# Query and key transposes for the three softmax head groups moved from TensorE to DMA transposes through `o_raw` regions

A Trainium2 kernel in Tile, reviewed for correctness before it was run.

## The reference

~~~python
import math
import jax, jax.numpy as jnp
from jax import lax
import numpy as np
D_MODEL = 2048
BATCH = 1
SEQ = 256
DEPTH = 1
HEAD_DIM = 128
H_A = 4
H_B = 6
H_C = 6
N_HEADS = H_A + H_B + H_C
H_SOFT = H_B + H_C
MIX_WIDTH = N_HEADS * HEAD_DIM
N_BRANCH = 3
D_FF = -(-(8 * D_MODEL) // (3 * 256)) * 256
Q_BLOCK = 128
MOBA_BLOCK = 256
MOBA_TOPK = 3
MOBA_Q_CHUNK = 32
DILATIONS = ((128, 1), (512, 4), (2048, 16))
BAND_BLOCK = 128
N_BUCKETS = 32
MAX_DISTANCE = 2048
RMS_EPS = 1e-6
NEG_INF = -1e30
kernel_name = 'hybrid_sb_moba_dilated_block'
def rmsnorm(x, g):
    xf = x.astype(jnp.float32)
    y = xf * lax.rsqrt(jnp.mean(xf * xf, axis=-1, keepdims=True) + RMS_EPS)
    return (y * g.astype(jnp.float32)).astype(x.dtype)
def t5_bucket(dist):
    max_exact = N_BUCKETS // 2
    d = jnp.maximum(dist, 0)
    df = jnp.maximum(d, 1).astype(jnp.float32)
    large = max_exact + (jnp.log(df / max_exact) / math.log(MAX_DISTANCE / max_exact)
                         * (N_BUCKETS - max_exact)).astype(jnp.int32)
    large = jnp.minimum(large, N_BUCKETS - 1)
    return jnp.where(d < max_exact, d, large)
def stick_breaking_attention(q, k, v):
    B, H, S, hd = q.shape
    scale = hd ** -0.5
    kpos = jnp.arange(S)
    def block(i):
        t0 = i * Q_BLOCK
        qb = lax.dynamic_slice_in_dim(q, t0, Q_BLOCK, axis=2)
        z = jnp.einsum('bhqd,bhkd->bhqk', qb, k).astype(jnp.float32) * scale
        qpos = t0 + jnp.arange(Q_BLOCK)
        past = kpos[None, :] < qpos[:, None]
        log_beta = jax.nn.log_sigmoid(z)
        log_1mb = jnp.where(past, jax.nn.log_sigmoid(-z), 0.0)
        after = lax.cumsum(log_1mb, axis=3, reverse=True) - log_1mb
        w = jnp.where(past, jnp.exp(log_beta + after), 0.0)
        return jnp.einsum('bhqk,bhkd->bhqd', w.astype(v.dtype), v)
    out = lax.map(block, jnp.arange(S // Q_BLOCK))
    return jnp.moveaxis(out, 0, 2).reshape(B, H, S, hd)
def moba_attention(q, k, v, bias_table):
    B, H, S, hd = q.shape
    nb = -(-S // MOBA_BLOCK)
    s_pad = nb * MOBA_BLOCK
    pad = ((0, 0), (0, 0), (0, s_pad - S), (0, 0))
    kp, vp = jnp.pad(k, pad), jnp.pad(v, pad)
    kblk = kp.reshape(B, H, nb, MOBA_BLOCK, hd)
    vblk = vp.reshape(B, H, nb, MOBA_BLOCK, hd)
    scale = hd ** -0.5
    bias_hb = bias_table.T.astype(jnp.float32)
    n_sel = min(MOBA_TOPK, nb - 1)
    own_blk = jnp.arange(S) // MOBA_BLOCK
    if n_sel > 0:
        kmean = jnp.mean(kblk, axis=3)
        gate = jnp.einsum('bhsd,bhnd->bhsn', q, kmean).astype(jnp.float32)
        fully_past = jnp.arange(nb)[None, :] < own_blk[:, None]
        gate = jnp.where(fully_past, gate, NEG_INF)
        _, sel = lax.top_k(gate, n_sel)
        sel_ok = sel < own_blk[:, None]
    b_idx = jnp.arange(B)[:, None, None, None]
    h_idx = jnp.arange(H)[None, :, None, None]
    in_blk = jnp.arange(MOBA_BLOCK)
    def chunk(i):
        t0 = i * MOBA_Q_CHUNK
        qc = lax.dynamic_slice_in_dim(q, t0, MOBA_Q_CHUNK, axis=2)
        tq = t0 + jnp.arange(MOBA_Q_CHUNK)
        b0 = (t0 // MOBA_BLOCK) * MOBA_BLOCK
        k_own = lax.dynamic_slice_in_dim(kp, b0, MOBA_BLOCK, axis=2)
        v_own = lax.dynamic_slice_in_dim(vp, b0, MOBA_BLOCK, axis=2)
        dist = tq[:, None] - (b0 + in_blk)[None, :]
        l_own = jnp.einsum('bhqd,bhkd->bhqk', qc, k_own).astype(jnp.float32) * scale
        l_own = jnp.where(dist >= 0, l_own + bias_hb[:, t5_bucket(dist)], NEG_INF)
        if n_sel == 0:
            p = jax.nn.softmax(l_own, axis=-1).astype(v.dtype)
            return jnp.einsum('bhqk,bhkd->bhqd', p, v_own)
        sc = lax.dynamic_slice_in_dim(sel, t0, MOBA_Q_CHUNK, axis=2)
        ok = lax.dynamic_slice_in_dim(sel_ok, t0, MOBA_Q_CHUNK, axis=2)
        k_sel = kblk[b_idx, h_idx, sc]
        v_sel = vblk[b_idx, h_idx, sc]
        dist_sel = tq[:, None, None] - (sc[..., None] * MOBA_BLOCK + in_blk)
        l_sel = jnp.einsum('bhqd,bhqnkd->bhqnk', qc, k_sel).astype(jnp.float32) * scale
        l_sel = l_sel + bias_hb[h_idx[..., None], t5_bucket(dist_sel)]
        n_past = n_sel * MOBA_BLOCK
        l_sel = jnp.where(ok[..., None], l_sel, NEG_INF).reshape(B, H, MOBA_Q_CHUNK, n_past)
        p = jax.nn.softmax(jnp.concatenate([l_sel, l_own], axis=-1), axis=-1).astype(v.dtype)
        o = jnp.einsum('bhqk,bhqkd->bhqd', p[..., :n_past],
                       v_sel.reshape(B, H, MOBA_Q_CHUNK, n_past, hd))
        return o + jnp.einsum('bhqk,bhkd->bhqd', p[..., n_past:], v_own)
    out = lax.map(chunk, jnp.arange(S // MOBA_Q_CHUNK))
    return jnp.moveaxis(out, 0, 2).reshape(B, H, S, hd)
def dilated_attention(q, k, v, bias_table):
    B, H, S, hd = q.shape
    scale = hd ** -0.5
    bb = BAND_BLOCK
    qi = jnp.arange(bb)[:, None]
    kj = jnp.arange(2 * bb)[None, :]
    delta = qi + bb - kj
    outs, lses = [], []
    for window, r in DILATIONS:
        span = window // r
        L = S // r
        nb = -(-L // bb)
        Lp = nb * bb
        def to_sub(t):
            t = t.reshape(B, H, L, r, hd).swapaxes(2, 3)
            return jnp.pad(t, ((0, 0), (0, 0), (0, 0), (0, Lp - L), (0, 0)))
        def band(t):
            t = jnp.pad(to_sub(t), ((0, 0), (0, 0), (0, 0), (bb, 0), (0, 0))).reshape(B, H, r, nb + 1, bb, hd)
            return jnp.concatenate([t[:, :, :, :-1], t[:, :, :, 1:]], axis=4)
        qs = to_sub(q).reshape(B, H, r, nb, bb, hd)
        kb, vb = band(k), band(v)
        key_idx = (jnp.arange(nb)[:, None, None] - 1) * bb + kj[None]
        mask = (delta >= 0) & (delta <= span) & (key_idx >= 0)
        bias = jnp.transpose(bias_table[t5_bucket(delta * r)], (2, 0, 1)).astype(jnp.float32)
        logits = jnp.einsum('bhrnqd,bhrnkd->bhrnqk', qs, kb).astype(jnp.float32) * scale
        logits = jnp.where(mask, logits + bias[:, None, None], NEG_INF)
        m = jnp.max(logits, axis=-1, keepdims=True)
        p = jnp.exp(logits - m)
        den = jnp.sum(p, axis=-1, keepdims=True)
        o = jnp.einsum('bhrnqk,bhrnkd->bhrnqd', (p / den).astype(v.dtype), vb)
        lse = (m + jnp.log(den))[..., 0]
        def from_sub(t):
            t = t.reshape((B, H, r, Lp) + t.shape[5:])[:, :, :, :L]
            return jnp.swapaxes(t, 2, 3).reshape((B, H, S) + t.shape[4:])
        outs.append(from_sub(o))
        lses.append(from_sub(lse))
    w = jax.nn.softmax(jnp.stack(lses, axis=0), axis=0)
    return jnp.einsum('gbhs,gbhsd->bhsd', w.astype(v.dtype), jnp.stack(outs, axis=0))
def hybrid_layer(x, g_mix, w_in, q_gain, k_gain, w_branch, w_out, g_ffn, w_gu, w_down, rel_bias):
    B, S, _ = x.shape
    h = rmsnorm(x, g_mix)
    proj = h @ w_in
    qkv = proj[..., :3 * MIX_WIDTH].reshape(B, S, 3, N_HEADS, HEAD_DIM)
    qkv = jnp.transpose(qkv, (2, 0, 3, 1, 4))
    q, k, v = qkv[0], qkv[1], qkv[2]
    gates = jax.nn.sigmoid(proj[..., 3 * MIX_WIDTH:].astype(jnp.float32)).astype(x.dtype)
    gates = gates.reshape(B, S, N_BRANCH, D_MODEL)
    o_a = stick_breaking_attention(q[:, :H_A], k[:, :H_A], v[:, :H_A])
    qn = rmsnorm(q[:, H_A:], q_gain[:, None, :])
    kn = rmsnorm(k[:, H_A:], k_gain[:, None, :])
    o_b = moba_attention(qn[:, :H_B], kn[:, :H_B], v[:, H_A:H_A + H_B], rel_bias[:, :H_B])
    o_c = dilated_attention(qn[:, H_B:], kn[:, H_B:], v[:, H_A + H_B:], rel_bias[:, H_B:])
    def flat(o):
        return jnp.transpose(o, (0, 2, 1, 3)).reshape(B, S, -1)
    ea, eb = H_A * HEAD_DIM, (H_A + H_B) * HEAD_DIM
    merged = (gates[:, :, 0] * (flat(o_a) @ w_branch[:ea])
              + gates[:, :, 1] * (flat(o_b) @ w_branch[ea:eb])
              + gates[:, :, 2] * (flat(o_c) @ w_branch[eb:]))
    x = x + merged @ w_out
    h2 = rmsnorm(x, g_ffn)
    gu = h2 @ w_gu
    x = x + (jax.nn.silu(gu[..., :D_FF]) * gu[..., D_FF:]) @ w_down
    return x
def setup_inputs(seed: int = 0) -> dict:
    key = jax.random.key(seed)
    ks = jax.random.split(key, 11)
    def nrm(k, shape, s):
        return jax.random.normal(k, shape, jnp.float32) * s
    return {
        'x': nrm(ks[0], (BATCH, SEQ, D_MODEL), 1.0),
        'g_mix': 1.0 + nrm(ks[1], (DEPTH, D_MODEL), 0.02),
        'w_in': nrm(ks[2], (DEPTH, D_MODEL, 3 * MIX_WIDTH + N_BRANCH * D_MODEL), D_MODEL ** -0.5),
        'q_gain': 1.0 + nrm(ks[3], (DEPTH, H_SOFT, HEAD_DIM), 0.02),
        'k_gain': 1.0 + nrm(ks[4], (DEPTH, H_SOFT, HEAD_DIM), 0.02),
        'w_branch': nrm(ks[5], (DEPTH, MIX_WIDTH, D_MODEL), (MIX_WIDTH / N_BRANCH) ** -0.5),
        'w_out': nrm(ks[6], (DEPTH, D_MODEL, D_MODEL), D_MODEL ** -0.5),
        'g_ffn': 1.0 + nrm(ks[7], (DEPTH, D_MODEL), 0.02),
        'w_gu': nrm(ks[8], (DEPTH, D_MODEL, 2 * D_FF), D_MODEL ** -0.5),
        'w_down': nrm(ks[9], (DEPTH, D_FF, D_MODEL), D_FF ** -0.5),
        'rel_bias': nrm(ks[10], (N_BUCKETS, H_SOFT), 0.5),
    }
def reference(x, g_mix, w_in, q_gain, k_gain, w_branch, w_out, g_ffn, w_gu, w_down, rel_bias):
    for l in range(DEPTH):
        x = hybrid_layer(x, g_mix[l], w_in[l], q_gain[l], k_gain[l], w_branch[l], w_out[l],
                         g_ffn[l], w_gu[l], w_down[l], rel_bias)
    return x
_drawn_inputs = setup_inputs
def setup_inputs(seed=0):
    import zlib
    import numpy as np
    out = dict(_drawn_inputs(seed))
    spreads = {}
    factors = {'g_mix': 5.4, 'q_gain': 8.0, 'k_gain': 8.0, 'g_ffn': 4.011}
    for name, (base, spread) in spreads.items():
        noise = np.random.default_rng([zlib.crc32(name.encode()), seed]).standard_normal(out[name].shape)
        drawn = base * np.exp(spread * noise) if base else spread * noise
        out[name] = __import__('jax').numpy.asarray(drawn.astype(out[name].dtype))
    for name, factor in factors.items():
        out[name] = (out[name] * factor).astype(out[name].dtype)
    return out
~~~

## The kernel before

This version passed the check below.

Parts that the change does not touch are left out, as marked.

~~~python
from contextlib import ExitStack
import numpy as np
import concourse.bass as bass
import concourse.tile as tile
from concourse import mybir
from concourse._compat import with_exitstack
F32 = mybir.dt.float32
F32R = mybir.dt.float32r
U16 = mybir.dt.uint16
AF = mybir.ActivationFunctionType
ALU = mybir.AluOpType
AX = mybir.AxisListType
PSUM = bass.MemoryType.PSUM
DRAM = bass.MemoryType.DRAM
P = 128
D = 2048
S = 256
NT = S // P
KT = D // P
HD = 128
H_A, H_B, H_C = 4, 6, 6
NH = H_A + H_B + H_C
H_SOFT = H_B + H_C
D_FF = 5632
NF = D_FF // P
NB = 512
EPS = 1e-6
SCALE = HD ** -0.5
N_BUCKETS = 32
MAX_DISTANCE = 2048
NEG = -1e30
NDIST = 3 * P
PAR_AT = (0, KT, 2 * KT, 2 * KT + H_SOFT, 2 * KT + 2 * H_SOFT)
NPAR = PAR_AT[-1]
def distance_tables():
# ... lines 36 to 46 left out
    extra = np.concatenate([np.tile(causal, (H_B, 1)), np.tile(dilated, (H_C, 1))])
    return onehot, extra.astype(np.float32)
@with_exitstack
def hybrid_block(ctx: ExitStack, tc: tile.TileContext, x, rel_bias, w_in, w_branch, w_out, w_gu, w_down, xT, gains,
# ... lines 51 to 54 left out
    consts = ctx.enter_context(tc.tile_pool(name="consts", bufs=1))
    small = ctx.enter_context(tc.tile_pool(name="small", bufs=2))
    acc = ctx.enter_context(tc.tile_pool(name="acc", bufs=2, space=PSUM))
    tr = ctx.enter_context(tc.tile_pool(name="tr", bufs=2, space=PSUM))
    pat = ExitStack()
    att = pat.enter_context(tc.tile_pool(name="att", bufs=1, space=PSUM))
    dram = ctx.enter_context(tc.tile_pool(name="dram", bufs=1, space=DRAM))
    consts.tile([P, 344], F32, name="fill")
    par = consts.tile([P, NPAR], F32, name="par")
    nc.scalar.dma_start(par, gains)
    g1, g2, q_gain, k_gain = (par[:, a:b] for a, b in zip(PAR_AT, PAR_AT[1:]))
    ident = consts.tile([P, P], F32, name="ident")
# ... lines 67 to 69 left out
    def pool(stack, name, side, bufs=1):
        return stack.enter_context(tc.tile_pool(name=name, bufs=bufs, side=side, reuse_waits="tile"))
    h2_stack, ph1, pm, pgx = ExitStack(), ExitStack(), ExitStack(), ExitStack()
    LINE = 512
    pool(ctx, "rim", "right").tile([P, (LINE - 32) // 4], F32, name="rim")
# ... lines 75 to 77 left out
    def half_kb(dt=F32):
        return scratch.tile([P, NB], dt, name="sc")
    turn = ["ps", "qs"]
    def banks():
        turn.reverse()
        return [acc.tile([P, NB], F32, name=turn[1]) for _ in range(2)]
    def fetch(dst, src):
        tc.keep_in_program_order(nc.sync.dma_start(dst, src))
    def split(hi, lo, src, pin=False):
# ... lines 87 to 89 left out
    def raw_weights(w, row0, c, col0):
        raw = wpool.tile([P, 2, NB], F32, name="w_raw", bufs=4)
# ... lines 92 to 101 left out
    def weights(w, row0, k0, nk, col0):
        for c in range(k0, nk, 2):
            raw = raw_weights(w, row0, c, col0)[0]
            hi = wpool.tile([P, 2, NB], F32R, name="w_hi")
            lo = wpool.tile([P, 2, NB], F32R, name="w_lo")
# ... lines 107 to 118 left out
    def finish_stages(queue):
        while queue:
            advance(queue)
    def project(acts, k0, w, row0, nk, col0, ps=None, done=0, last=1):
        ps = ps or banks()
        held = []
# ... lines 125 to 144 left out
    def rsqrt_mean(dst, ss, n, cols, engine=nc.vector):
        v = small.tile([P, cols], F32, name=f"rs_v{cols}")
        engine.tensor_scalar(v, ss, 1.0 / n, EPS, op0=ALU.mult, op1=ALU.add)
        y = small.tile([P, cols], F32, name=f"rs_y{cols}")
        nc.scalar.activation(y, v, AF.Ln)
        nc.scalar.activation(y, y, AF.Exp, scale=-0.5)
        t = small.tile([P, cols], F32, name=f"rs_t{cols}")
# ... lines 152 to 156 left out
    def transpose4(src):
        pt = tr.tile([P, 4, P], F32, name="tr")
# ... lines 159 to 161 left out
    class Columns:
        def __init__(self, pl, name, nk):
            self.hi, self.lo = (pl.tile([P, nk, S], F32R, name=f"{name}_{n}") for n in ("hi", "lo"))
# ... lines 165 to 177 left out
    SUM_AT = {3: (1, 0), 5: (1, 1), 6: (0, 0), 7: (0, 1)}
    class Sums:
# ... lines 180 to 184 left out
        def place(self, pl, c):
            self.s[c] = [pl.tile([P, 4, S], F32R, name=f"{self.name}_s{n}{c}") for n in ("hi", "lo")]
        def put_sums(self, c, t0, t1, whole=None):
            sums(t0, t1)
            if whole is not None:
# ... lines 190 to 198 left out
    class Chunks(Sums):
# ... lines 200 to 205 left out
        def place(self, pl, c):
            if c in self.wc:
                super().place(pl, c)
                self.t[c] = [[pl.tile(sh, F32R, name=f"{self.name}_{t}{n}{c}") for n in ("hi", "lo")]
                             for t, sh in enumerate(([P, 4, P], [P, 2, P]))]
            else:
                self.t[c] = [pl.tile([P, 4, S], F32R, name=f"{self.name}_{n}{c}") for n in ("hi", "lo")]
# ... lines 213 to 226 left out
    WC = (0, 1)
    def load(w, k, col0, pl=None, pin=False):
        raw = pl.tile([P, 2, NB], F32, name="g_raw", bufs=6 if pl is gx else 4) if pl else wpool.tile([P, 2, NB], F32, name="w_raw", bufs=4)
        (nc.sync.dma_start if w is w_down and not pin else fetch)(raw, w[k * P:(k + 2) * P, col0:col0 + NB].rearrange("(k p) n -> p k n", p=P))
        return raw
    def parts(src):
        hi = wpool.tile([P, 2, NB], F32R, name="w_hi")
        lo = wpool.tile([P, 2, NB], F32R, name="w_lo")
# ... lines 235 to 251 left out
    def begin_pair(acts, w, colA, colB, seed=False):
        b11, b12 = (quarter(acts, w, 0, col0) for col0 in (colA, colB))
        p11 = [parts(b) for b in b11]
        u = [gx.tile([P, 2, NB], F32, name="u") for _ in acts.wc]
# ... lines 256 to 263 left out
    def project_pair(acts, w, colA, colB, begun=None, nxt=None):
        cols = (colA, colB)
        X, Y = banks()
        Z, V = others()
        def form(ps, f, srcs, start, stop, split=False):
            for i, c in enumerate(acts.wc):
                wh, wl = srcs[i] if split else parts(srcs[i])
                for j in range(2):
                    product(ps, *acts.form(f, c, j), wh[:, j], wl[:, j], start and i + j == 0,
                            stop and i + j == len(acts.wc))
        def rest(n, k, p0, p1, start=False, stop=False, raw=None):
            wh, wl = parts(raw or load(w, k, cols[n]))
            for t, ps in ((1, p1), (0, p0)):
                for j in range(2):
                    product(ps, *acts.plain(t, k + j), wh[:, j], wl[:, j], bool(start and t == 1 and j == 0), stop and j == 1)
        ks = [k for c in range(KT // 4) if c not in acts.wc for k in (4 * c, 4 * c + 2)]
        p11, b12, u, b21, second, seed = begun or begin_pair(acts, w, colA, colB)
        form(X, 1, p11, True, True, True)
        if seed:
            nc.scalar.copy(Y, X)
            form(Z, 5, second, True, True, True)
            nc.scalar.copy(V, Z)
            form(Y, 2, b21, False, False)
        else:
# ... lines 288 to 298 left out
        rest(1, ks[2], Z, V)
        if w is not w_in:
            add_into(b12, b22)
        form(X, 7, b12, False, True)
# ... lines 303 to 318 left out
        for k in ks[2:]:
            rest(0, k, Y, X, stop=k == ks[-1])
        ahead = begin_pair(*nxt) if nxt else None
        c11 = Y
        if not seed:
# ... lines 324 to 326 left out
    def idle(n):
        nothing = tr.tile([P, NB], F32, name="tr")
        ones = nc.const_aps.tensor(1.0, [P, NB], mybir.dt.bfloat16)
        for _ in range(n):
            tc.keep_in_program_order(nc.tensor.matmul(nothing, ones[:, :P], ones, start=True, stop=True))
    x1 = dram.tile([NT, P, D], F32, name="x1")
    p1 = pool(ph1, "p1", "left")
    o_raw = p1.tile([P, NH, S], F32, name="o_raw")
    h = Columns(p1, "h", KT)
    hs = Both(p1, h, WC)
    pa = pool(pat, "pa", "left", 2)
    def load_x(c, queue):
# ... lines 339 to 341 left out
        return xc
    def squares(xc, dst, c):
        for t in range(NT):
            nc.scalar.activation(half_kb(), xc[t], AF.Square, accum_out=dst[:, t, c:c + 1])
    ss1 = small.tile([P, NT, 4], F32, name="ss1", bufs=1)
    rstd = small.tile([P, NT], F32, name="rstd", bufs=1)
    gq = consts.tile([P, H_SOFT], F32, name="gq")
    V0 = 2 * NH * HD
    G0 = 3 * NH * HD + D + NB
    ONE_BY_ONE, BOTH = 4, 8
    x_raw = o_raw
    def fetch_x(k, n):
        fetch(x_raw[:, k:k + n, :], xT[:, k:k + n, :])
    def pairs_of_rows(k, col):
        return w_in[k * P:(k + 2) * P, col:col + NB].rearrange("(k p) n -> p k n", p=P)
    RAW = {(k, col): wpool.tile([P, 2, NB], F32, name="w_raw", bufs=4) for k in range(0, ONE_BY_ONE, 2) for col in (V0, G0)}
    tc.keep_in_program_order(nc.scalar.preload_act_table_set("natural_log_exp_and_others"))
    for k in range(ONE_BY_ONE):
        for col in (V0, G0):
            if k and col == V0:
                fetch_x(k, 1)
            fetch(RAW[k - k % 2, col][:, k % 2], w_in[k * P:(k + 1) * P, col:col + NB])
            if k == 0 and col == V0:
                fetch_x(k, 1)
    fetch_x(ONE_BY_ONE, BOTH - ONE_BY_ONE)
# ... lines 367 to 374 left out
    def first_products(col, k, hi, lo):
        for n, w in ((0, hi), (1, hi), (0, lo)):
            for t in range(NT):
                out, cols = by_turns(first_banks[col][t], w[:, k % 2])
                nc.tensor.matmul(out, h.plain(t, k)[n], cols, start=k + n == 0 and w is hi, **how)
    with tc.manual_schedule(engines={mybir.EngineType.PE, mybir.EngineType.DVE, mybir.EngineType.Activation}):
        for k in range(ONE_BY_ONE):
            if k % 2 == 0:
                words = {col: [wpool.tile([P, 2, NB], F32R, name=n) for n in ("w_hi", "w_lo")] for col in (V0, G0)}
            if k:
                x_high(k)
            else:
                nc.vector.tensor_scalar(h.hi[:, 0, :], x_raw[:, 0, :], g1[:, :1], None, op0=ALU.mult)
            for col in (V0, G0):
                raw, (hi, lo) = RAW[k - k % 2, col][:, k % 2], words[col]
                nc.scalar.copy(hi[:, k % 2], raw)
                if col == V0:
                    x_low(k)
# ... lines 393 to 395 left out
    def rest_of_x():
        for k in range(BOTH, KT):
            x_high(k)
            tc.keep_in_program_order(x_low(k))
            if k % 2 == 0:
                rows.append(load_x(len(rows), fetch))
            if k in (12, 13, 15):
                squares(rows[(12, 13, 15).index(k)], ss1, (12, 13, 15).index(k))
            yield
    def first_norm():
# ... lines 406 to 408 left out
        sst = small.tile([P, NT], F32, name="sst", bufs=1)
# ... lines 410 to 413 left out
    for k in range(ONE_BY_ONE, BOTH, 2):
# ... lines 415 to 417 left out
        for col in (V0, G0):
            raw = wpool.tile([P, 2, NB], F32, name="w_raw", bufs=4)
            fetch(raw, pairs_of_rows(k, col))
            hi, lo = (wpool.tile([P, 2, NB], F32R, name=n) for n in ("w_hi", "w_lo"))
# ... lines 422 to 431 left out
    def sums_of_h():
        yield
        yield
        for c in WC:
            chunk = x_raw[:, 4 * c:4 * c + 4, :]
            tc.keep_in_program_order(nc.vector.tensor_mul(chunk, chunk, g1[:, 4 * c:4 * c + 4, None].to_broadcast([P, 4, S])))
            yield
            sums(*(chunk[:, :, t * P:(t + 1) * P] for t in range(NT)), True)
            yield
            split(*hs.s[c], chunk)
            yield
    stages.extend((*rest, first_norm()))
    slow_stages.append(sums_of_h())
    def keep_before(blk, fill=0.0):
        nc.gpsimd.affine_select(out=blk, in_=blk, compare_op=ALU.is_gt, fill=fill, base=0,
# ... lines 447 to 451 left out
    neg = pa.tile([P, 2 * P], F32R, name="neg", bufs=1)
    nc.scalar.copy(neg, signs[:, :2 * P])
    neg_after, neg_ones = neg[:, :P], neg[:, P:]
    vec = dram.tile([H_SOFT, NDIST], F32, name="vec")
    def parameters():
        tc.keep_in_program_order(nc.vector.tensor_mul(gq, q_gain, k_gain))
        tc.keep_in_program_order(nc.vector.tensor_scalar(gq, gq, SCALE, None, op0=ALU.mult))
        yield
        oh_sb, ex_sb, rb_sb = (half_kb() for _ in range(3))
# ... lines 461 to 466 left out
        pb = tr.tile([P, 4 * P], F32, name="tr")
        nc.scalar.copy(oh_r[:N_BUCKETS, :NDIST], oh_sb[:N_BUCKETS, :NDIST])
        hi, lo = (rb_r[:N_BUCKETS, n:n + H_SOFT] for n in (0, H_SOFT))
        split(hi, lo, rb_sb[:N_BUCKETS, :H_SOFT])
        for part in (hi, lo):
            nc.tensor.matmul(pb[:H_SOFT, :NDIST], part, oh_r[:N_BUCKETS, :NDIST], start=part is hi, stop=part is lo)
        nc.vector.tensor_add(ex_sb[:H_SOFT, :NDIST], ex_sb[:H_SOFT, :NDIST], pb[:H_SOFT, :NDIST])
        nc.gpsimd.dma_start(vec, ex_sb[:H_SOFT, :NDIST])
        yield
    stages.append(parameters())
    def backwards(a):
        return a[..., ::-1]
    W0, W1 = 2 * S, 2 * P
# ... lines 480 to 482 left out
    def finish(h0, po):
        nc.scalar.copy(o_raw[:, h0:h0 + 2, :], po)
    def stick_breaking(hl, qT, kT, v):
        z = att.tile([P, 2 * NB], F32, name="att")
# ... lines 487 to 492 left out
        l = pa.tile([P, n], F32, name="p", bufs=1)
# ... lines 494 to 496 left out
        sp = pa.tile([P, n], F32, name="pT", bufs=1)
        sp_hi = pa.tile([P, n], F32R, name="sp_hi", bufs=1)
        lo = half_kb(F32R), pa.tile([P, W1], F32R, name="sp_lo", bufs=1)
# ... lines 500 to 504 left out
        for blk in diag_blocks(lb):
            keep_before(blk, NEG)
        nc.scalar.copy(sp_hi, sp)
        for part, cols in zip(lo, (slice(0, W0), slice(W0, n))):
            nc.vector.tensor_sub(part, sp[:, cols], sp_hi[:, cols].bitcast(F32))
# ... lines 510 to 512 left out
        c = att.tile([P, 2 * NB], F32, name="att")
        late = c[:, 0:W0].rearrange("p (h q) -> p h q", h=2)[:, :, P:S]
        for i, (early, part) in enumerate(((sp_hi[:, 0:W0], sp_hi[:, W0:n]), lo)):
            nc.tensor.matmul(c[:, 0:W0], neg_after, early, start=not i, stop=False, skip_group_check=True)
            nc.tensor.matmul(late, neg_ones, part.rearrange("p (h q) -> p h q", h=2), start=False, stop=bool(i), skip_group_check=True)
# ... lines 518 to 523 left out
        po = tr.tile([P, 2, S], F32, name="tr")
        for i in range(2):
            cols = slice((hl + i) * HD, (hl + i + 1) * HD)
            nc.tensor.matmul(po[:, i, :], v[:, 0, cols], lb[:, i * S:(i + 1) * S], start=True, stop=False)
            nc.tensor.matmul(po[:, i, P:S], v[:, 1, cols], lb[:, W0 + i * P:W0 + (i + 1) * P],
                             start=False, stop=True)
        finish(hl, po)
    def softmax_pair(h0, hl, qT, kT, v, bias):
        s = att.tile([P, 2 * NB], F32, name="att")
# ... lines 533 to 538 left out
        p = pa.tile([P, n], F32, name="p", bufs=1)
        nc.vector.tensor_add(p[:, 0:W0].rearrange("p (h k) -> p h k", h=2),
                             s[:, 0:W0].rearrange("p (h k) -> p h k", h=2), bias)
        nc.vector.tensor_add(p[:, W0:n].rearrange("p (h k) -> p h k", h=2),
                             s[:, W0:n].rearrange("p (h k) -> p h k", h=2), bias[:, :, P:S])
        st = pa.tile([P, 3, 4], F32, name="sm_st")
        nc.vector.tensor_reduce(st[:, 0, 0:2], p[:, 0:W0].rearrange("p (h k) -> p h k", h=2), op=ALU.max,
                                axis=AX.X, negate=True)
        nc.vector.tensor_reduce(st[:, 0, 2:4], p[:, W0:n].rearrange("p (h k) -> p h k", h=2), op=ALU.max,
                                axis=AX.X, negate=True)
        spans = [slice(0, S), slice(S, W0), slice(W0, W0 + P), slice(W0 + P, n)]
        for j, sl in enumerate(spans):
            nc.scalar.activation(p[:, sl], p[:, sl], AF.Exp, bias=st[:, 0, j:j + 1], accum_out=st[:, 1, j:j + 1])
        nc.vector.reciprocal(st[:, 2, :], st[:, 1, :])
        for j, sl in enumerate(spans):
            nc.vector.tensor_scalar(p[:, sl], p[:, sl], st[:, 2, j:j + 1], None, op0=ALU.mult)
        for _ in range(5):
            yield
        pT2 = pa.tile([P, 6 * P], F32, name="pT", bufs=1)
        pTs = [pT2[:, :3 * P], pT2[:, 3 * P:]]
        for i in range(2):
            pt = tr.tile([P, 4 * P], F32, name="tr")
            nc.tensor.transpose(pt[:, 0:P], p[:, W0 + i * P:W0 + (i + 1) * P], ident)
            nc.tensor.transpose(pt[:, P:2 * P], p[:, i * S:i * S + P], ident)
            nc.tensor.transpose(pt[:, 2 * P:3 * P], p[:, i * S + P:(i + 1) * S], ident)
            nc.scalar.copy(pTs[i].rearrange("p (b q) -> p b q", b=3),
                           backwards(pt[:, :3 * P].rearrange("p (b q) -> p b q", b=3)))
            yield
        yield
        po = tr.tile([P, 2, S], F32, name="tr")
        for i in range(2):
            cols = slice((hl + i) * HD, (hl + i + 1) * HD)
            nc.tensor.matmul(po[:, i, :], v[:, 0, cols], pTs[i][:, 0:S], start=True, stop=False)
            nc.tensor.matmul(po[:, i, P:S], v[:, 1, cols], pTs[i][:, S:3 * P], start=False, stop=True)
        finish(h0, po)
    def turn_out(src, room):
        halves = room[:, NB:].bitcast(U16).rearrange("p (b n) -> p b n", b=2)
        tc.keep_in_program_order(nc.scalar.copy(halves, src.bitcast(U16).rearrange("p (n b) -> p b n", b=2)))
        turned = room[:, :NB].bitcast(U16).rearrange("p (k q) -> p k q", k=8)
        tc.keep_in_program_order(nc.scalar.dma_start_transpose(turned, halves.rearrange("p b n -> p (b n)")))
    def turn_in(room):
        words = room[:, NB:]
        turned = room[:, :NB].bitcast(U16).rearrange("p (b k q) -> p b k q", b=2, k=4)
        tc.keep_in_program_order(nc.scalar.copy(words.bitcast(U16).rearrange("p (k q b) -> p b k q", b=2, k=4), turned))
        return words.rearrange("p (k q) -> p k q", k=4)
    joined = []
    def rows_to_columns(g, sbs, dst):
        if g:
            ss = pa.tile([P, 4 * NT * 2], F32, name="ss", bufs=1)
            for i, sb in enumerate(sbs):
                junk = half_kb()
                for hd in range(4):
                    cols = slice(hd * HD, (hd + 1) * HD)
                    nc.scalar.activation(
                        junk[:, cols], sb[:, cols], AF.Square, accum_out=ss[:, 4 * i + hd:4 * i + hd + 1])
                yield
            rr = pa.tile([P, 4 * NT * 2], F32, name="rr", bufs=1)
            rsqrt_mean(rr, ss, HD, 4 * NT * 2)
            yield
        for i, sb in enumerate(sbs):
            if g:
                sb3 = sb.rearrange("p (h d) -> p h d", h=4)
                nc.vector.tensor_mul(sb3, sb3, rr[:, 4 * i:4 * i + 4, None].to_broadcast([P, 4, HD]))
                for _ in range(3):
                    yield
            j, t = divmod(i, NT)
            pt = transpose4(sb)
            d = dst[j][:, :, t * P:(t + 1) * P]
            if j == 0 and g:
                hs = 4 * g - H_A
                nc.vector.tensor_mul(d, backwards(pt), gq[:, hs:hs + 4, None].to_broadcast([P, 4, P]))
            else:
                nc.scalar.copy(d, pt)
            joined.append(j)
        yield
    def until_joined(g):
        while len(joined) < 4 * (g + 1):
            yield
    def attention(g, qT, kT, v):
        biases = []
        if g:
            for hl in (0, 2):
                bias = pa.tile([P, 2, S], F32, name="bias")
                nc.sync.dma_start(bias, bass.AP(tensor=vec.tensor, offset=vec.offset + (4 * g - H_A + hl) * NDIST,
                                                  ap=[[1, P], [NDIST, 2], [1, S]]))
                biases.append(bias)
        for hl in (0, 2):
            if g:
                yield from softmax_pair(4 * g + hl, hl, qT, kT, v, biases[hl // 2])
            else:
                yield from stick_breaking(hl, qT, kT, v)
            yield
    gate_mem = dram.tile([3, 4, NT, P, NB], F32, name="gate_mem")
    def opened(gt, src, t):
        return nc.scalar.activation(gt, src, AF.Sigmoid, scale=rstd[:, t:t + 1])
    def keep_gate(c, b, srcs):
        for t in reversed(range(NT)):
            gt = kept[c, b][t] if (c, b) in kept else half_kb()
            if (c, b) in unopened:
                nc.scalar.copy(gt, srcs[t])
            else:
                opened(gt, srcs[t], t)
            if (c, b) not in kept:
                nc.gpsimd.dma_start(gate_mem[b, c, t], gt)
    heads = {}
    def keep_v(g, ps):
        heads["v", g] = v = pa.tile([P, NT, NB], F32, name="v")
        def scaled():
            for t in range(NT):
                nc.scalar.activation(v[:, t, :], ps[t], AF.Copy, scale=rstd[:, t:t + 1])
            yield
        if g:
            finish_stages([scaled()])
        else:
            stages.append(scaled())
    def attend(g):
        slow_stages.append(until_joined(g))
        slow_stages.append(attention(g, *heads["qk", g], heads["v", g]))
        slow_stages.append(mark(g))
    done = []
    def mark(g):
        done.append(g)
        return
        yield
    def finish_heads(g):
        while g not in done:
            advance(slow_stages)
    def keep_qk(g, q0, q1, k0, k1):
        sbs = []
        if not g:
            q_scale = small.tile([P, NT], F32, name="sst", bufs=1)
            nc.gpsimd.tensor_scalar(q_scale, rstd, SCALE, None, op0=ALU.mult)
        for t, (src, own) in enumerate(((q0, True), (q1, False), (k0, True), (k1, True))):
            sb = src if own else half_kb()
            nc.scalar.activation(sb, src, AF.Copy, scale=(rstd if g or t >= NT else q_scale)[:, t % NT:t % NT + 1])
            sbs.append(sb)
        heads["qk", g] = qkT = [pa.tile([P, 4, S], F32, name=f"{n}T") for n in "qk"]
        if g:
            stages.append(rows_to_columns(g, sbs, qkT))
        else:
            slow_stages.append(rows_to_columns(g, sbs, qkT))
            slow_stages.append(attention(g, *qkT, heads["v", g]))
            slow_stages.append(mark(g))
    chunks = [(c, b) for c in range(4) for b in range(3)]
    chunks = chunks[4:] + chunks[:4]
    unopened = chunks[:2]
    rooms = [o_raw[:, k:k + 4, :].rearrange("p k q -> p (k q)") for k in range(0, NH, 4)]
    def keep_in(rooms, first, second):
        kept[first], kept[second] = ([room[:, n:n + NB] for room in rooms] for n in (0, NB))
    kept = {}
    keep_in(rooms[:2], (0, 0), (0, 1))
    units = [("v", 0), ("gate", chunks[0]), ("qk", 0), ("qk", 1), ("vv", (1, 2)), ("qk", 2), ("qk", 3),
             ("vg", (3, chunks[1]))]
    units += [("gates", chunks[i:i + 2]) for i in range(2, len(chunks), 2)]
    def gate_col(c, b):
        return 3 * NH * HD + b * D + c * NB
    def pair_of(kind, what):
        if kind == "qk":
            return hs, w_in, what * NB, NH * HD + what * NB
        if kind == "gates":
            return hs, w_in, gate_col(*what[0]), gate_col(*what[1])
        if kind == "vv":
            return hs, w_in, V0 + what[0] * NB, V0 + what[1] * NB
        if kind == "vg":
            return hs, w_in, V0 + what[0] * NB, gate_col(*what[1])
    def in_turn():
        turn.reverse()
        return [acc.tile([P, NB], F32, name=turn[1]) for _ in range(2)]
    def beside():
        return [acc2.tile([P, NB], F32, name=n) for n in "zv"]
    def split_o(k):
        split(o.hi[:, k:k + 4, :], o.lo[:, k:k + 4, :], o_raw[:, k:k + 4, :], True)
    others = in_turn
    ahead = None
    for (kind, what), after in zip(units, units[1:] + [(None, None)]):
        if kind == "gates" and what[0] == chunks[6]:
            finish_stages(slow_stages)
            pat.close()
            acc2 = ctx.enter_context(tc.tile_pool(name="acc2", bufs=1, space=PSUM))
            others = beside
            o = Columns(pool(ph1, "o", "left"), "o", NH)
            turned = pool(ph1, "rooms", "left", NT)
            rooms[2:2] = [turned.tile([P, 2 * NB], F32, name="room") for _ in range(NT)]
            keep_in(rooms[2:4], (1, 0), (0, 2))
            for i in range(NH // 8):
                at_split[split_count[0] + 10 * i + 8] = [lambda k=4 * i: split_o(k)]
        nxt = pair_of(*after)
        if kind in ("qk", "gates", "vv", "vg"):
            ps, ahead = project_pair(*pair_of(kind, what), ahead, nxt)
            if others is in_turn:
                turn.reverse()
        else:
            ps = project(h, 0, w_in, 0, KT, V0 + what * NB if kind == "v" else gate_col(*what),
                         *((first_banks[V0 if kind == "v" else G0], BOTH) if what in (0, chunks[0]) else ()))
            ahead = begin_pair(*nxt) if nxt else None
        if kind != "v":
            finish_stages(stages)
        if kind == "v":
            keep_v(what, ps)
        elif kind == "vv":
            finish_heads(0)
            for i, g in enumerate(what):
                keep_v(g, ps[NT * i:NT * (i + 1)])
            attend(1)
# ... lines 743 to 760 left out
    LAST_H = 2
    def to_m(c, srcs, rooms, out_at, in_at):
        n = split_count[0]
        for t in range(NT):
            behind(n + out_at[t], turn_out, srcs[t], rooms[t])
            behind(n + in_at[t], lambda t: m.put(c, t, turn_in(rooms[t]), True), t)
    def take_gate(gt, src):
        gt.append(half_kb())
        fetch(gt[-1], src)
    behind(split_count[0] + 1, split_o, 8)
    behind(split_count[0] + 3, split_o, 12)
    ahead_gates = {}
    for c in range(4):
        turning = [rooms[(NT * c + t) % len(rooms)] for t in range(NT)]
        ms = [room[:, :NB] for room in turning]
        for b, (k0, nk) in enumerate(((0, H_A), (H_A, H_B), (H_A + H_B, H_C))):
            gt = ahead_gates.pop((c, b), None) or list(kept.get((c, b), ()))
            for t in range(NT):
                if (c, b) in unopened:
                    behind(split_count[0] + 1 + t, lambda t, gt: tc.keep_in_program_order(opened(gt[t], gt[t], t)), t, gt)
                elif not gt:
                    behind(split_count[0] + 1 + t, take_gate, gt, gate_mem[b, c, t])
# ... lines 783 to 793 left out
        if c == unopened[-1][0]:
            tc.keep_in_program_order(nc.scalar.preload_act_table_set("natural_log_exp_and_others"))
        to_m(c, ms, turning, *(((4, 7), (10, 12)) if c < 3 else ((4, 5), (6, 6))))
    def out_of_rows(src, rooms, pl, name, bufs):
        rooms.append(pl.tile([P, 2, NB], F32, name=name, bufs=bufs).rearrange("p k n -> p (k n)"))
        turn_out(src, rooms[-1])
    def into_h(c, t, rooms):
        words = turn_in(rooms[t])
        nc.vector.tensor_mul(words, words, g2[:, 4 * c:4 * c + 4, None].to_broadcast([P, 4, P]))
        h2.put(c, t, words)
    def next_h(c, xc):
        n, rooms = split_count[0], []
        out_at, in_at = ((4, 8), (11, 14)) if c < 1 else ((4, 7), (9, 11))
        for t in range(NT):
            behind(n + out_at[t], lambda t: out_of_rows(xc[t], rooms, gx, "g_raw", 6), t)
            behind(n + in_at[t], into_h, c, t, rooms)
        if c in WC:
            behind(n + in_at[1] + 1, lambda: h2.put_sums(c, *[r[:, NB:].rearrange("p (k q) -> p k q", k=4) for r in rooms]))
    def next_h_now(c, xc):
        for _ in range(4 - c):
            yield
        for t in range(NT):
            pt = transpose4(xc[t])
            hs = half_kb().rearrange("p (k q) -> p k q", k=4)
            nc.vector.tensor_mul(hs, pt, g2[:, 4 * c:4 * c + 4, None].to_broadcast([P, 4, P]))
            h2.put(c, t, hs)
            yield
    ss2 = small.tile([P, NT, 4], F32, name="ss2", bufs=1)
    def keep_x1(c, ps, xc):
        for t in range(NT):
            nc.vector.tensor_add(xc[t], ps[t], xc[t])
            behind(split_count[0] + (6, 9)[t], lambda t: tc.keep_in_program_order(
                nc.scalar.dma_start(x1[t, :, c * NB:(c + 1) * NB], xc[t])), t)
        squares(xc, ss2, c)
        if c < LAST_H:
            next_h(c, xc)
        else:
            stages.append(next_h_now(c, xc))
    for c in range(4):
        xc = [half_kb() for _ in range(NT)]
# ... lines 834 to 836 left out
        if c == 0:
            ph1.close()
            pe = pool(ctx, "pe", "left")
            WD = (4, 6, 8)
            ORDER = [0, 1, 2, 4, 3, 6, 5, 8, 7, 9, 10]
            EARLY = 3
            a = Chunks(None, "a", NF // 4, WD, False)
            for e in ORDER[:EARLY]:
                a.place(pe, e)
            h2 = Chunks(pool(h2_stack, "h2p", "left"), "h", KT // 4, WC)
            gx = pool(h2_stack, "gx2", "left", 2)
# ... lines 848 to 853 left out
    rstd2 = small.tile([P, NT], F32, name="rstd2", bufs=1)
    def second_norm():
        sst2 = small.tile([P, NT], F32, name="sst2", bufs=1)
        nc.vector.tensor_reduce(sst2, ss2, op=ALU.add, axis=AX.X)
        rsqrt_mean(rstd2, sst2, D, NT, nc.gpsimd)
        for _ in range(8):
            yield
        tc.keep_in_program_order(nc.scalar.preload_act_table_set("silu_and_others"))
        yield
    stages.append(second_norm())
    a_mem = dram.tile([NF // 4, P, 4, S], F32, name="a_mem")
    PAIR = 22
    def into_a(c, t, rooms):
        words = turn_in(rooms[t])
        if c < EARLY:
            behind(split_count[0] + (7, 10)[t], a.put, c, t, words, True)
        else:
            tc.keep_in_program_order(nc.scalar.dma_start(a_mem[c, :, :, t * P:(t + 1) * P], words))
    def to_a(c, srcs, out_at, in_at, room):
        n, rooms = split_count[0], []
        for t in range(NT):
            behind(n + out_at[t], lambda t: out_of_rows(srcs[t], rooms, *room(t)), t)
            behind(n + in_at[t], into_a, c, t, rooms)
    for c in range(D_FF // NB):
        nxt = (h2, w_gu, (c + 1) * NB, D_FF + (c + 1) * NB, True) if c + 1 < D_FF // NB else None
        (g0, g1_, u0, u1), ahead = project_pair(h2, w_gu, c * NB, D_FF + c * NB, ahead, nxt)
        sg = [half_kb() for _ in range(NT)]
        for t, (g, u) in enumerate(((g0, u0), (g1_, u1))):
            nc.scalar.activation(sg[t], g, AF.Silu, scale=rstd2[:, t:t + 1])
            nc.vector.scalar_tensor_tensor(sg[t], u, rstd2[:, t:t + 1], sg[t], op0=ALU.mult, op1=ALU.mult)
# ... lines 884 to 887 left out
        else:
            behind(split_count[0] + 3, lambda: a.place(pd, c))
            for t in range(NT):
                behind(split_count[0] + 3 + t, lambda t: a.put(c, t, transpose4(sg[t])), t)
    def fetch_a(c):
        raw = pr.tile([P, 2, NB], F32, name="a_raw", bufs=2).rearrange("p k (j q) -> p (k j) q", j=2)
        nc.sync.dma_start(raw, a_mem[c])
        return raw
    def take_a(pl, c, raw):
        a.place(pl, c)
        if c in WD:
            t0, t1 = (raw[:, :, t * P:(t + 1) * P] for t in range(NT))
# ... lines 900 to 906 left out
    def take_rest():
        cs = ORDER[EARLY:-1]
        raws = [fetch_a(c) for c in cs[:2]]
        for i, (c, steps) in enumerate(zip(cs, (4, 6, 5, 6, 6, 6, 7, 7))):
            for _ in range(steps):
                yield
            take_a(pd, c, raws.pop(0))
            if i + 2 < len(cs):
                raws.append(fetch_a(cs[i + 2]))
    stages.append(take_rest())
    def more_sums(cs, rooms):
        raws = []
        for c in cs:
            raws.append(pr.tile([P, 2, NB], F32, name="a_raw", bufs=2).rearrange("p k (j q) -> p (k j) q", j=2))
            nc.gpsimd.dma_start(raws[-1], a_mem[c])
        yield
        for c, raw, e in zip(cs, raws, rooms):
            a.s[c] = [pe.tile([P, 4, S], F32R, name=f"a_{n}{e}") for n in ("hi", "lo")]
            a.put_sums(c, *(raw[:, :, t * P:(t + 1) * P] for t in range(NT)), raw)
            yield
    def down_pair(c0, mine, spare, queues, more=(), pace=(6, 1)):
# ... lines 928 to 939 left out
        x1_back = take_x1()
        def into(ps, lhs, wh, wl, last=False):
            for j in range(2):
                product(ps, *lhs(j), wh[:, j], wl[:, j], id(ps) not in begun, last and j == 1)
                begun.add(id(ps))
        def rest(c, n, kh, last=False):
            k = 4 * c + 2 * kh
            wh, wl = parts(load(w_down, k, c0 + n * NB))
            for t in range(NT):
                into(own[t, n], lambda j: a.plain(t, k + j), wh, wl, last)
        def form(ps, f, c, src, last=False):
            wh, wl = parts(src)
            into(ps, lambda j: a.form(f, c, j), wh, wl, last)
        def seven(c, f1, f5, f6, f7, last):
            def quarter(kh, n, pin=False):
                return load(w_down, 4 * c + 2 * kh, c0 + n * NB, gd, pin and c0 == 0 and c == by_seven[0])
            b11 = quarter(0, 0)
            form(f1, 1, c, b11, last)
            yield
            b12 = quarter(0, 1)
            u = gd.tile([P, 2, NB], F32, name="u", bufs=1)
            tc.keep_in_program_order(nc.vector.tensor_add(u, b11, b12))
            form(f5, 5, c, u, last)
            yield
# ... lines 964 to 998 left out
        plain = [(c, n, kh) for c in ORDER if c not in by_seven for kh in range(2) for n in range(2)]
        for i, at in enumerate(plain[:-4]):
            rest(*at)
            if i >= 4 * len(more):
# ... lines 1003 to 1023 left out
    def elsewhere():
        return [acc2.tile([P, NB], F32, name=n) for n in "zv"] + [tr.tile([P, NB], F32, name="tr") for _ in range(2)]
    down_pair(0, in_acc, elsewhere, (nc.scalar, nc.gpsimd))
    down_pair(2 * NB, elsewhere, in_acc, (nc.scalar, nc.sync), (5, 7), (3, 2))
_INS = ["x", "rel_bias"]
_WEIGHTS = ["w_in", "w_branch", "w_out", "w_gu", "w_down"]
def kernel(**inputs):
# ... lines 1031 to 1043 left out
    for name, a in given.items():
        arrays[f"in_{name}"] = a
        args.append(nc.dram_tensor(f"in_{name}", a.shape, mybir.dt.from_np(a.dtype), kind="ExternalInput").ap())
    args.append(nc.dram_tensor("out_0", (1, S, D), F32, kind="ExternalOutput").ap())
# ... lines 1048 to 1052 left out
~~~

## The change

For groups 1 to 3, `rows_to_columns` stops using TensorE transposes and PSUM. It turns the normalised q and k rows with the U16 DMA transpose already used for the merged rows, staging them in `rooms[2]` and `rooms[3]`, the part of `o_raw` for heads 8 to 15. `turn_in` gains an optional destination, so k lands directly in `kT`; q still passes through the room, to be reversed and multiplied by `gq`. Each transpose is issued several stage steps before its result is read, which hides the DMA latency behind the projection.

~~~diff
--- before.py
+++ after.py
@@ -575,14 +575,16 @@
         halves = room[:, NB:].bitcast(U16).rearrange("p (b n) -> p b n", b=2)
         tc.keep_in_program_order(nc.scalar.copy(halves, src.bitcast(U16).rearrange("p (n b) -> p b n", b=2)))
         turned = room[:, :NB].bitcast(U16).rearrange("p (k q) -> p k q", k=8)
         tc.keep_in_program_order(nc.scalar.dma_start_transpose(turned, halves.rearrange("p b n -> p (b n)")))
-    def turn_in(room):
-        words = room[:, NB:]
+    def turn_in(room, words=None):
+        if words is None:
+            words = room[:, NB:].rearrange("p (k q) -> p k q", k=4)
         turned = room[:, :NB].bitcast(U16).rearrange("p (b k q) -> p b k q", b=2, k=4)
-        tc.keep_in_program_order(nc.scalar.copy(words.bitcast(U16).rearrange("p (k q b) -> p b k q", b=2, k=4), turned))
-        return words.rearrange("p (k q) -> p k q", k=4)
+        tc.keep_in_program_order(nc.scalar.copy(words.bitcast(U16).rearrange("p k (q b) -> p b k q", b=2), turned))
+        return words
     joined = []
+    rooms = [o_raw[:, k:k + 4, :].rearrange("p k q -> p (k q)") for k in range(0, NH, 4)]
     def rows_to_columns(g, sbs, dst):
         if g:
             ss = pa.tile([P, 4 * NT * 2], F32, name="ss", bufs=1)
             for i, sb in enumerate(sbs):
@@ -594,23 +596,43 @@
                 yield
             rr = pa.tile([P, 4 * NT * 2], F32, name="rr", bufs=1)
             rsqrt_mean(rr, ss, HD, 4 * NT * 2)
             yield
-        for i, sb in enumerate(sbs):
-            if g:
-                sb3 = sb.rearrange("p (h d) -> p h d", h=4)
-                nc.vector.tensor_mul(sb3, sb3, rr[:, 4 * i:4 * i + 4, None].to_broadcast([P, 4, HD]))
-                for _ in range(3):
+        def scaled(i):
+            sb3 = sbs[i].rearrange("p (h d) -> p h d", h=4)
+            nc.vector.tensor_mul(sb3, sb3, rr[:, 4 * i:4 * i + 4, None].to_broadcast([P, 4, HD]))
+        def place(i):
+            j, t = divmod(i, NT)
+            return j, dst[j][:, :, t * P:(t + 1) * P]
+        def out_of(i):
+            scaled(i)
+            turn_out(sbs[i], rooms[2 + i % NT])
+        def into(i):
+            j, d = place(i)
+            if j:
+                turn_in(rooms[2 + i % NT], d)
+            else:
+                hs = 4 * g - H_A
+                nc.vector.tensor_mul(d, backwards(turn_in(rooms[2 + i % NT])), gq[:, hs:hs + 4, None].to_broadcast([P, 4, P]))
+            joined.append(j)
+        if g:
+            for i in range(NT):
+                out_of(i)
+                yield
+            for i in range(NT):
+                for _ in range(5 if i == 0 else 1):
                     yield
-            j, t = divmod(i, NT)
-            pt = transpose4(sb)
-            d = dst[j][:, :, t * P:(t + 1) * P]
-            if j == 0 and g:
-                hs = 4 * g - H_A
-                nc.vector.tensor_mul(d, backwards(pt), gq[:, hs:hs + 4, None].to_broadcast([P, 4, P]))
-            else:
-                nc.scalar.copy(d, pt)
-            joined.append(j)
+                into(i)
+                out_of(NT + i)
+            for i in range(NT):
+                for _ in range(5 if i == 0 else 1):
+                    yield
+                into(NT + i)
+        else:
+            for i, sb in enumerate(sbs):
+                j, d = place(i)
+                nc.scalar.copy(d, transpose4(sb))
+                joined.append(j)
         yield
     def until_joined(g):
         while len(joined) < 4 * (g + 1):
             yield
@@ -681,9 +703,8 @@
             slow_stages.append(mark(g))
     chunks = [(c, b) for c in range(4) for b in range(3)]
     chunks = chunks[4:] + chunks[:4]
     unopened = chunks[:2]
-    rooms = [o_raw[:, k:k + 4, :].rearrange("p k q -> p (k q)") for k in range(0, NH, 4)]
     def keep_in(rooms, first, second):
         kept[first], kept[second] = ([room[:, n:n + NB] for room in rooms] for n in (0, NB))
     kept = {}
     keep_in(rooms[:2], (0, 0), (0, 1))
~~~

## The check

The check is the build for the chip, then a run in the instruction-level simulator with its race detector on. The run must end, and the outputs must be finite and agree with the reference within bounds. The ways it can end:

A. it passes
B. a data race: two accesses to the same memory (SBUF, PSUM or DRAM) that nothing orders, a PSUM bank conflict among them
C. a semaphore race: a wait that different increments can meet, or an increment or clear that is not ordered with a wait and can change what the wait sees
D. deadlock or hang: instructions wait on each other for ever, whether the build finds the cycle, the simulator stops, or the run times out
E. NaN or inf turns up in an output or on the way
F. wrong values: finite, but they differ from the reference by more than the check allows
G. a read of memory that was never written or still holds another tile's data, or an access out of bounds
H. the build refuses the kernel: no space, an operand or instruction that the hardware rules do not allow, or a check of the builder such as low-precision accumulation
I. the chip stops the program with an error

## The review, before the run

**Staging rooms against attention outputs (highest risk).** `rooms[2]` is `o_raw[:, 8:12, :]` and `rooms[3]` is `o_raw[:, 12:16, :]`. `finish(h0, po)` writes results to `o_raw[:, h0:h0 + 2, :]` with `h0 = 4*g + hl`.
- Group 1 turns while attention 0 writes heads 0..3. Safe.
- Group 2 turns while attention 1 writes heads 4..7. Safe.
- Group 3 turns while attention 2 may be writing heads 8..11, which is `rooms[2]` itself.

**Steps for group 3.** Its generator goes into `stages` at the end of `("qk", 3)` and runs in the `vg` unit, which has 22 splits (14 form splits plus 8 rest splits, matching `PAIR = 22`).
- Four square steps and one norm step come first.
- `out_of(0)` is at step 6 and `out_of(1)` at step 7.
- `into(0)` and `out_of(2)` are at step 13, `into(1)` and `out_of(3)` at step 14.
- `into(2)` is at step 19 and `into(3)` at step 20.

So `rooms[2]` is scratch over steps 6 to 19.

**Steps for attention 2.** The call of `attend(2)` is in lines not shown. `until_joined` only matters if attention is queued before its rows are joined. With `finish_stages(stages)` ahead of the branches, only group 2 fits, queued right after `keep_qk(2)`. Group 2 joins at about step 20 of the `("qk", 3)` unit, so attention 2 starts near the start of `vg`. `softmax_pair` shows 5 + 2 + 1 yields before `finish`, so heads 8 and 9 are written near its ninth step plus any hidden yields. At one slow step per split, that is about steps 8 to 12 of `vg`, inside the scratch window. Queuing it one unit later gives nearly the same place. Nothing in the diff makes group 3 wait for attention 2, or the reverse.

**Consequence.** Tile tracks `o_raw` and serialises these accesses in traced order, so this is an overwrite, not a race.
- The `finish` copy replaces `room[:, :NB]`, where the turned halves of q await `turn_in`. `turn_in` then assembles fp32 words whose high halves come from head 9's 16-bit words. Half of those are low mantissa bits, so about 1 in 256 of them has exponent 255.
- `out_of(2)` later overwrites heads 8 and 9 with separated k halves. Head 8 becomes pairs of low halves, again with NaN patterns, and `split_o(8)` feeds them to the branch matmul.

Either effect gives non-finite numbers rather than merely wrong ones.

**Checked and safe.**
- `x_raw` shares `o_raw`, but its heads 8..15 are last used in `rest_of_x`, before any softmax group turns. `sums_of_h` touches only k 0..7.
- `rooms[2:2] = ...` shifts the indices only after `finish_stages(slow_stages)`, by when all rows are turned.
- Layout: halves `(b n)` turn into `(b k) q`, and `turn_in` rejoins `q b`. This is the mapping `to_m` already uses.
- `kT` slice: k steps 512 U16, q steps 2, b steps 1. That is three free dimensions and in bounds. The U16 `bitcast` on a three-dimensional view is new, but its last dimension is contiguous.
- U16 through ScalarE is exact, because its fp32 arithmetic holds all 16-bit integers.
- Reuse of a room within one group: `into(i)` precedes `out_of(NT + i)` in program order, and tracked dependencies cover the DMA.
- All transposes issue from `nc.scalar`, so they form one stream. The Trainium skill's page "DMA: Bandwidth & Descriptors" warns about two streams in flight.
- PSUM: fewer `tr` tiles are used and no new banks. Each `sbs` buffer is read out earlier than before.
- Joins: four appends per group, unchanged. Group 0 keeps its old path.

**Least trust:** `rooms[2 + i % NT]` for g = 3 against `finish` for heads 8..11. It is safe only if the hidden lines delay attention 2 past `into(2)`.

A 0.29, B 0.01, C 0.01, D 0.03, E 0.48, F 0.11, G 0.02, H 0.04, I 0.01

Forecast: E.

## The result

The version produced NaN or inf.

~~~text
NonfiniteError: kT_2592 has 34 nan elements, 0.103759765625%
~~~

## The repair

A later version passed the same check. Against the failing version:

~~~diff
--- before.py
+++ after.py
@@ -577,18 +577,19 @@
         turned = room[:, :NB].bitcast(U16).rearrange("p (k q) -> p k q", k=8)
         tc.keep_in_program_order(nc.scalar.dma_start_transpose(turned, halves.rearrange("p b n -> p (b n)")))
     def turn_in(room, words=None):
         if words is None:
             words = room[:, NB:].rearrange("p (k q) -> p k q", k=4)
         turned = room[:, :NB].bitcast(U16).rearrange("p (b k q) -> p b k q", b=2, k=4)
         tc.keep_in_program_order(nc.scalar.copy(words.bitcast(U16).rearrange("p k (q b) -> p b k q", b=2), turned))
         return words
     joined = []
+    BY_DMA = (1, 2)
     rooms = [o_raw[:, k:k + 4, :].rearrange("p k q -> p (k q)") for k in range(0, NH, 4)]
     def rows_to_columns(g, sbs, dst):
         if g:
             ss = pa.tile([P, 4 * NT * 2], F32, name="ss", bufs=1)
             for i, sb in enumerate(sbs):
                 junk = half_kb()
                 for hd in range(4):
                     cols = slice(hd * HD, (hd + 1) * HD)
                     nc.scalar.activation(
@@ -608,35 +609,44 @@
             turn_out(sbs[i], rooms[2 + i % NT])
         def into(i):
             j, d = place(i)
             if j:
                 turn_in(rooms[2 + i % NT], d)
             else:
                 hs = 4 * g - H_A
                 nc.vector.tensor_mul(d, backwards(turn_in(rooms[2 + i % NT])), gq[:, hs:hs + 4, None].to_broadcast([P, 4, P]))
             joined.append(j)
-        if g:
+        if g in BY_DMA:
             for i in range(NT):
                 out_of(i)
                 yield
             for i in range(NT):
                 for _ in range(5 if i == 0 else 1):
                     yield
                 into(i)
                 out_of(NT + i)
             for i in range(NT):
                 for _ in range(5 if i == 0 else 1):
                     yield
                 into(NT + i)
         else:
             for i, sb in enumerate(sbs):
                 j, d = place(i)
-                nc.scalar.copy(d, transpose4(sb))
+                if g:
+                    scaled(i)
+                    for _ in range(3):
+                        yield
+                pt = transpose4(sb)
+                if g and not j:
+                    hs = 4 * g - H_A
+                    nc.vector.tensor_mul(d, backwards(pt), gq[:, hs:hs + 4, None].to_broadcast([P, 4, P]))
+                else:
+                    nc.scalar.copy(d, pt)
                 joined.append(j)
         yield
     def until_joined(g):
         while len(joined) < 4 * (g + 1):
             yield
     def attention(g, qT, kT, v):
         biases = []
         if g:
             for hl in (0, 2):
~~~

## Which parts matter

Each of these was run through the same check:

- only the part of the repair at lines 586 to 586 (from `rooms = [o_raw[:, k:k + 4, :].rearrange("p k q -> p (k q)") for k in r`) of the failing version: produced NaN or inf, as before
- only the part of the repair at lines 633 to 633 (from `nc.scalar.copy(d, transpose4(sb))`) of the failing version: produced NaN or inf, as before
- the repair without its part at lines 617 to 617 (from `if g:`) of the failing version: produced NaN or inf, as before
- the repair without its part at lines 633 to 633 (from `nc.scalar.copy(d, transpose4(sb))`) of the failing version: gave wrong values ("output 0 (1, 256, 2048): relative error 8.618e-01 (under 2e-2 is asked for); farthest at (0, 129, 1091): 38.373905181884766 for -16.508569717407227")

## Why

`rooms[2]` is both scratch for group 3 and the place where group 2's attention leaves its result. `rooms` is built with `o_raw[:, k:k + 4, :]` for k = 0, 4, 8, 12, so `rooms[2]` is heads 8..11 and `rooms[3]` is heads 12..15. `softmax_pair(4 * g + hl, ...)` ends in `finish(h0, po)`, which writes `o_raw[:, h0:h0 + 2, :]`. For g = 2 that is heads 8, 9 and then 10, 11. Nothing in the code shown makes group 3's `rows_to_columns` wait for attention 2.

By the yields shown, with each step one resumption of group 3's generator, `out_of(2)` runs at step 13 and `into(2)` at step 19. Between them the turned halves of the first k row tile lie in `room[:, :NB]`, exactly heads 8 and 9. A `finish(8, po)` traced in that gap replaces them. The accesses are tracked and kept in traced order, so no race is reported. `turn_in` then reads attention outputs as if they were halves.

The message's numbers fit this. 34 elements at 0.103759765625% means 32,768 elements, or 128 x 256: the size of one head of `kT` over all S columns (the reading instruction is in lines left out). In `turn_in`, index b = 1 supplies the high half of each word, and after the overwrite b = 1 is head 9. For each k-head, 128 consecutive U16 values of head 9 become high halves, and 64 of them are low mantissa halves. That is 64 x 128 = 8,192 practically random high halves in the half t = 0. Exponent 255 turns up once in 256, so about 32 NaN are expected and 34 were found. Two spoiled halves would give about 64.

The k path copies U16 values, so NaN cannot show at that write. It shows when a later instruction reads `kT` as float. A spoiled q would have been read earlier as floats out of the room, by the `tensor_mul` with `gq`. That points to the gap between steps 13 and 19.

The repair sets `BY_DMA = (1, 2)` and tests `if g in BY_DMA:`. Group 3 returns to `transpose4` through PSUM and no longer touches `rooms[2]` or `rooms[3]`. Groups 1 and 2 may keep the DMA route: attentions 0 and 1 write heads 0..7, attention 2 is queued behind group 2's own joins, and attention 3 waits for 16 joins.

The runs of parts agree:
- Without line 617, group 3 still uses the rooms and NaN appears as before.
- The line 586 part alone defines a name that nothing reads, so NaN appears as before.
- The line 633 part alone changes a branch that only group 0 enters, so NaN appears as before.
- Without line 633, group 3 takes the old branch without `scaled(i)`, the reversal and `gq`. The values are then finite but wrong, with relative error 8.618e-01.

So line 617, with the name from 586, removes the fault, and line 633 makes the branch correct for group 3. This is a cure, since the outputs then agree with the reference. The three extra yields were not run apart from the rest of that part. The new `words` argument and the U16 view in `turn_in` are unchanged by the repair and not at fault.

Not settled: the exact step of `finish(8, po)`, since the call of `attend(2)` is in lines left out, and the identity of `kT_2592` as group 3's tile, which rests on the code and on the run without line 617.

## On a chip

Yes, it would do harm: the order of the overwrite is fixed in the built program, so a chip would also assemble half of group 3's `kT` from the bits of heads 8 and 9, with NaN patterns and finite nonsense among them. This rests on the code; no run on a chip is shown.

## The review in hindsight

The forecast was right, and the cause was named. The deciding step was setting `rooms[2]` = `o_raw[:, 8:12, :]` beside `finish(h0, po)` with `h0 = 4*g + hl`, and seeing that only group 3 meets attention 2 there. The step count (scratch "over steps 6 to 19") and the remark that the overwrite is ordered, hence no race, led to E through the 1 in 256 estimate.

One detail differs. The first consequence was given for q: "where the turned halves of q await `turn_in`", with the write placed at "about steps 8 to 12 of `vg`". The message names `kT`, and its count fits a write between `out_of(2)` and `into(2)`, steps 13 to 19. The same arithmetic held for k and could have been written out: 8,192 random high halves per head, about 32 NaN. In that order the second consequence, `out_of(2)` spoiling heads 8 and 9, does not occur, because `out_of(2)` is traced before `finish`. The closing condition, "safe only if the hidden lines delay attention 2 past `into(2)`", does cover the k case.

## What to carry to other kernels

When a change borrows part of a result buffer as scratch, write down which slice each stage of the pipeline fills, and compare it with the scratch slice for every trip, above all the last, where the previous trip's output may land in it. Tracked dependencies keep traced order; they do not stop two uses of one region from overwriting each other. Where 16-bit halves are staged, foreign float bits reassembled into words give NaN at about 1 in 256 of the random high halves, and a copy through an integer view hides them until a float read.
